# A change to a kernel

A Trainium2 kernel in raw Bass. Each change is traced through the code before it is run; then its result is given, and at the end why.

## The inputs

From the reference program:

~~~python
D_MODEL = 1024
BATCH = 1
SEQ = 1024
DEPTH = 1
MEM_LEN = 256
EXPAND = 2
D_MIX = EXPAND * D_MODEL
GLA_HEADS = 4
GLA_HEAD_K = 128
GLA_HEAD_V = 256
GLA_KEY_WIDTH = GLA_HEADS * GLA_HEAD_K
GLA_VAL_WIDTH = GLA_HEADS * GLA_HEAD_V
GLA_LOWRANK = 16
GLA_GATE_TAU = 16.0
HGRN_HEADS = 4
HGRN_HEAD_DIM = 128
HGRN_WIDTH = HGRN_HEADS * HGRN_HEAD_DIM
LB_FLOOR = 1e-30
XATTN_HEADS = 4
XATTN_HEAD_DIM = 128
XATTN_WIDTH = XATTN_HEADS * XATTN_HEAD_DIM
SPLIT_SIZES = (GLA_KEY_WIDTH, GLA_KEY_WIDTH, GLA_VAL_WIDTH, GLA_LOWRANK,
               HGRN_WIDTH, HGRN_WIDTH, HGRN_WIDTH,
               XATTN_WIDTH,
               D_MIX)
D_IN_PROJ = 6160
CHUNK = 16
NORM_EPS = 1e-6
PLE_DIM = 256
CHUNK_2 = 128
A_GROUPS = 8
A_GROUP_DIM = D_MODEL // A_GROUPS
A_WIDTH = A_GROUPS * A_GROUP_DIM
B_HEADS = 8
B_QK_DIM = 64
B_V_DIM = 2 * B_QK_DIM
B_QK_WIDTH = B_HEADS * 2 * B_QK_DIM
B_WIDTH = B_HEADS * B_V_DIM
Q_BLOCK = 128
ROPE_THETA = 10000.0
LN_EPS = 1e-5
RMS_EPS = 1e-5
def setup_inputs(seed=0):
    out = dict(first_inputs(seed))
    for name, value in second_inputs(seed + 1).items():
        if name != "x":
            out[name + "_2"] = value
    return out
def setup_inputs(seed=0):
    import zlib
    import numpy as np
    out = dict(_drawn_inputs(seed))
    spreads = {}
    factors = {'gla_b_gate': 3.449,
     'a_ln_g_2': 35.718,
     'a_ln_b_2': 64.0,
     'a_b_s_2': 8.0,
     'b_lam_q1_2': 3.693,
     'b_lam_k1_2': 8.0,
     'b_lam_q2_2': 64.0,
     'b_lam_k2_2': 64.0,
     'b_subln_g_2': 8.0}
    for name, (base, spread) in spreads.items():
        noise = np.random.default_rng([zlib.crc32(name.encode()), seed]).standard_normal(out[name].shape)
        drawn = base * np.exp(spread * noise) if base else spread * noise
        out[name] = __import__('jax').numpy.asarray(drawn.astype(out[name].dtype))
    for name, factor in factors.items():
        out[name] = (out[name] * factor).astype(out[name].dtype)
    return out
~~~

## The kernel

This version passes the check below. Parts that the changes do not touch are left out, as marked.

~~~python
from contextlib import ExitStack
import concourse.bass as bass
import concourse.mybir as mybir
import numpy as np
F32 = mybir.dt.float32
F32R = mybir.dt.float32r
I32 = mybir.dt.int32
ACT = mybir.ActivationFunctionType
ALU = mybir.AluOpType
AX = mybir.AxisListType
P = 128
TOK = 1024
D = 1024
KT = D // P
NT = TOK // P
HALF = 512
# ... lines 17 to 24 left out
HEADS = 4
# ... lines 26 to 51 left out
def build(nc, I, out):
# ... lines 53 to 67 left out
    with ctx:
# ... lines 69 to 72 left out
        ident = sb("ident", [P, P])
# ... lines 74 to 78 left out
        norm_half = sb("norm_half", [P, 4])
# ... lines 80 to 109 left out
        with ExitStack() as own:
# ... lines 111 to 122 left out
            ron = sb("rec_on", [P, 2, 2 * P], F32, own)
            rjunk = sb("rec_junk", [P, 2 * P], F32, own)
            rmx = sb("rec_mx", [P, 2, HALF], F32, own)
# ... lines 126 to 191 left out
        def bank(n, count=1):
            return ctx.enter_context(nc.psum_tensor(f"bank{n}", [P, count, HALF], F32))
        ps_gemm = [bank(0)[:, 0, :], bank(1)[:, 0, :]]
        ps_a = bank(2, 2)
        ps_b = bank(4, 2)
        ps_6, ps_7 = bank(6)[:, 0, :], bank(7)[:, 0, :]
        ps_fill = [ps_a[:, 0, :], ps_a[:, 1, :], ps_b[:, 0, :], ps_b[:, 1, :]]
# ... lines 199 to 462 left out
        def p0_sp(sp):
            sp.dma_start(mem_in[:], I["mem"].rearrange("(t p) d -> p t d", p=P)).then_inc(mem_ld, 16)
            for to, of in ((ident, "ident"), (cols, "cols"), (causal, "causal")):
# ... lines 466 to 520 left out
        def memory_out(dve, n):
            dve.wait_ge(mem_prod, n + 1)
            of = ps_6 if n % 2 == 0 else ps_7
# ... lines 524 to 546 left out
        def bounds_dve(dve):
            nc.vector.tensor_scalar(norm_half[:], cols[:, GLAN:GLAN + 4], 0.5, None, ALU.mult)
# ... lines 549 to 565 left out
        def memory_product(pe, n):
# ... lines 567 to 570 left out
            o = (ps_6 if n % 2 == 0 else ps_7)[:, 0:MEM]
# ... lines 572 to 577 left out
        def p0_pe(pe):
            pe.wait_ge(consts_in, 48)
            pe.wait_ge(scaled, MT)
            for k in range(KT):
                if k >= 4:
                    pe.wait_ge(mem_ev, k - 3)
                for t in range(MT):
                    last = nc.tensor.transpose(ps_fill[k % 4][:, t * P:(t + 1) * P],
                                               mem_in[:, t, k * P:(k + 1) * P], ident[:])
# ... lines 587 to 596 left out
        def fill_transposes(pe, x, n0, ready, before, halves_=range(2)):
            for n in range(halves_[0] * KT, (halves_[-1] + 1) * KT):
                fill_transpose(pe, x, n0, ready, before, n)
        def fill_transpose(pe, x, n0, ready, before, n):
# ... lines 601 to 605 left out
            for j in range(CH):
                last = nc.tensor.transpose(ps_fill[n % 4][:, j * P:(j + 1) * P],
                                           x[:, CH * h + j, k * P:(k + 1) * P], ident[:])
# ... lines 609 to 623 left out
        def p1_sp(sp):
# ... lines 625 to 635 left out
            load_values(sp, 0, gla, 0)
            load_values(sp, 0, gla, 1)
            all_stored(sp, gemm1)
            load_gate(sp, 0, gla, 0)
            load_gate(sp, 0, gla, 1)
        def p1_pe(pe):
            gemm_pe(pe, gemm1[:1], lambda k, h: h * KT + k)
            pe.wait_ge(gl_low, 1)
            for h in range(2):
                for k in range(KT):
                    ah, al = [x[:, k, h * HALF:(h + 1) * HALF] for x in (at_hi, at_lo)]
                    nc.tensor.matmul(ps_b[:, h, :], gl_hi[:, k, :], ah, start=(k == 0), stop=(k == KT - 1),
                                     skip_group_check=True)
                    last = nc.tensor.matmul(ps_b[0:96, h, :], gl_hi[:, k, 0:96], al, start=False, stop=(k == KT - 1),
# ... lines 650 to 656 left out
        def low_rank_gates(pe, h):
# ... lines 658 to 661 left out
            for n in range(2):
                last = nc.tensor.matmul((ps_a, ps_b)[h % 2][:, n, :], up_hi[:, h * P:(h + 1) * P],
                                        glrT[:, n * HALF:(n + 1) * HALF], start=True, stop=True)
            last.then_inc(z_prod, 1)
        def p1_act(act):
            gemm_act(act, gemm1[:1])
            for h in range(2):
                act.wait_ge(gl_prod, h + 1)
                nc.scalar.activation(glrT[:, h * HALF:(h + 1) * HALF], ps_b[:, h, :], ACT.Copy).then_inc(gl_out, 1)
# ... lines 671 to 681 left out
            for n in range(s.n):
                for i in range(4):
# ... lines 684 to 686 left out
                    if n == 1:
                        decays(act, 0, gla, i // 2, i % 2)
# ... lines 689 to 705 left out
        def gate_inputs(act, pair):
            for h in (2 * pair, 2 * pair + 1):
# ... lines 708 to 710 left out
                nc.scalar.activation(lz[:, h % 2, :], (ps_a, ps_b)[h % 2][:].rearrange("p a n -> p (a n)"),
                                     ACT.Identity, bias=cols[:, GLAB + h:GLAB + h + 1]).then_inc(z_in, 1)
        def gate_logs(act, pair, part):
            d = 4 * pair
            for h in range(2):
# ... lines 716 to 718 left out
                elif part == 1:
# ... lines 720 to 725 left out
        def forget_logs(act, head, part):
# ... lines 727 to 731 left out
            elif part == 1:
                act.wait_ge(g_act, a + 1)
                nc.scalar.activation(e, e, ACT.Ln, bias=1.0).then_inc(g_act, 1)
            elif part == 2:
# ... lines 736 to 744 left out
        def p1_dve(dve):
            for h in range(2):
                dve.wait_ge(gl_out, h + 1)
                low = glrT[LOW_COPY, h * HALF:(h + 1) * HALF]
                nc.vector.tensor_tensor(low, ps_b[LOW_COPY, h, :], low.bitcast(F32), ALU.subtract).then_inc(gl_low, 1)
            for n in range(2):
                for h in range(2):
                    z = lz[:, h, :]
                    dve.wait_ge(z_in, 2 * n + h + 1)
                    if n:
                        dve.wait_ge(g_act, 4)
                    nc.vector.scalar_tensor_tensor(lt[h][:], z, -1.0, z, ALU.mult, ALU.min).then_inc(g_dve, 1)
                for h in range(2):
                    dve.wait_ge(g_act, 4 * n + h + 3)
                    if n:
                        dve.wait_ge(g_st, 32)
                    nc.vector.scalar_tensor_tensor(lg[h][:], lz[:, h, :], 0.0, le[h][:], ALU.min,
                                                   ALU.subtract).then_inc(g_dve, 1)
            first_dve(dve)
            dve.wait_ge(gl_ld, 48)
            with dve.Fori(0, HEADS) as it:
                a, d = 2 * HEADS, 2 * HEADS
                floor, diff, rest = [lbc[:, n, bass.ds(it, 1)] for n in (4, 5, 6)]
                z = lf[:, bass.ds(it, 1), :].rearrange("p o n -> p (o n)")
                t, e, g, k = lt[0][:], le[0][:], lg[0][:], lk[:]
                nc.vector.scalar_tensor_tensor(t, z, -1.0, z, ALU.mult, ALU.min).then_inc(g_dve, 1)
                dve.wait_ge(g_act, it * 5 + (a + 2))
                nc.vector.scalar_tensor_tensor(t, z, 0.0, e, ALU.min, ALU.subtract).then_inc(g_dve, 1)
                dve.wait_ge(g_dve, it * 8 + (d + 2))
                dve.wait_ge(k_st, it * 16 + 16)
                nc.vector.tensor_tensor(k, t, z, ALU.subtract).then_inc(g_dve, 1)
                dve.wait_ge(g_dve, it * 8 + (d + 3))
                nc.vector.tensor_scalar(z, t, diff, None, ALU.add).then_inc(g_dve, 1)
                dve.wait_ge(g_dve, it * 8 + (d + 4))
                nc.vector.scalar_tensor_tensor(e, z, -1.0, z, ALU.mult, ALU.min).then_inc(g_dve, 1)
                dve.wait_ge(g_dve, it * 8 + (d + 5))
                nc.vector.tensor_scalar(z, z, 0.0, None, ALU.max).then_inc(g_dve, 1)
                dve.wait_ge(g_dve, it * 8 + (d + 6))
                dve.wait_ge(g_st, it * 16 + 16 * HEADS)
                dve.wait_ge(g_act, it * 5 + (a + 5))
                nc.vector.scalar_tensor_tensor(g, z, floor, e, ALU.add, ALU.add).then_inc(g_dve, 1)
                nc.vector.tensor_scalar(k, k, rest, None, ALU.mult).then_inc(g_dve, 1)
            rec_mask(dve, 0, 0)
            rec_sum(dve, 0, 0)
            rec_place(dve, 0, 0)
        r_const, r_in_g = sem("r_const"), [sem("r_in_g0"), sem("r_in_g1")]
        r_in_b, r_in_qk, r_in_v = [[sem(f"{n}{h}") for h in range(2)] for n in ("r_in_b", "r_in_qk", "r_in_v")]
        r_b, r_D, r_E = (sem(n) for n in ("r_b", "r_D", "r_E"))
        r_Z, r_Zs, r_sc, r_kt = sem("r_Z"), sem("r_Zs"), sem("r_sc"), sem("r_kt")
        r_kTe = credited("r_kTe", "act", 1)
        r_kv = credited("r_kv", "pe", 1)
        r_S = credited("r_S", "dve", 7)
        r_M = credited("r_M", "dve", 2)
        r_C, r_Q = sem("r_C"), sem("r_Q")
        r_R = credited("r_R", "dve", 1)
        r_o = credited("r_o", "pe", 8)
        r_ss, r_rs = sem("r_ss"), sem("r_rs")
        r_on = credited("r_on", "act", 2)
        r_F = credited("r_F", "pe", 2)
        r_mx = credited("r_mx", "dve", 1)
        r_st = credited("r_st", "sp", 16)
        gate_th, gate_silu = sem("gate_th"), sem("gate_silu")
        class Mixer:
            def __init__(self, nv, scale, q, k, at):
                self.nv, self.scale, self.q, self.k, self.at = nv, scale, q, k, at
        gla = Mixer(2, 1.0 / TAU, feat1[Q1:, :], feat1[K1:, :], 0)
        hgrn = Mixer(1, 1.0, feat1[HQ - HEADS * P:, :], hgk, HEADS * P)
        r_banks = (ps_b[:, 1, :], ps_6)
        ps_keys, ps_kv = ps_b[:, 0, 0:P], ps_b[:, 0, 2 * P:]
        def every_head(eng, body):
            for head in range(2 * HEADS):
                body(eng, head, gla if head < HEADS else hgrn,
                     None if head == 2 * HEADS - 1 else gla if head < HEADS - 1 else hgrn)
        REC_AT = gemm_rec[0].first
        REC_BLOCKS = sum(s.n for s in gemm_rec)
        REC_PARTS = REC_BLOCKS * 4 * PARTS // (2 * HEADS * NT)
        def rec_block(n):
            return gemm_rec[n // 2], 0, n % 2
        def rec_tile(n):
            return *rec_block(n // 4), n % 4
        def rec_tiles_of(head, c):
            n = (head * NT + c) * REC_PARTS
            return range(n // PARTS, (n + REC_PARTS) // PARTS)
        def beside_chunk(pe, head, c, parts):
            for n in parts:
                part = (head * NT + c) * REC_PARTS + n
                gemm_part(pe, *rec_tile(part // PARTS), part % PARTS)
        def half(h):
            return slice(h * HALF, (h + 1) * HALF)
        def load_gates(sp, head, h):
            sp.dma_start(rb[:, half(h)], logg[bass.ds(row_of(sp, head), P), half(h)]).then_inc(r_in_b[h], 16)
        def load_qk(sp, row, mixer, h):
            for to, of in ((rq, mixer.q), (rk, mixer.k)):
                sp.dma_start(to[:, half(h)], of[bass.ds(row, P), half(h)]).then_inc(r_in_qk[h], 16)
        def load_values(sp, head, mixer, h):
            w = mixer.nv * P
            col = head * w + mixer.at if isinstance(head, int) else sp.snap(head * w + mixer.at)
            sp.dma_start(rv[:, CH * h:CH * (h + 1), 0:w], tok1[half(h), bass.ds(col, w)].rearrange("(t p) n -> p t n", p=P)
                         ).then_inc(r_in_v[h], 16)
        def mixed(sp, head, mixer):
            w = mixer.nv * P
            return bass.ds(head * w + mixer.at if isinstance(head, int) else sp.snap(head * w + mixer.at), w)
        def load_gate(sp, head, mixer, h):
            rows = mixed(sp, head, mixer)
            sp.dma_start(rgt[:, h, 0:mixer.nv, :], feat1[GATE:GATE + 2 * D, half(h)][rows, :].rearrange("(v p) n -> p v n", p=P)
                         ).then_inc(r_in_g[h], 16)
        def block_stored(sp, block):
            for n in range(SLOTS):
                sp.wait_ge(stored[n], 16 * (REC_AT + block + 2))
        def gate_stored(sp, head):
            if 2 <= head < HEADS:
                block_stored(sp, head - 2)
            elif head >= HEADS:
                block_stored(sp, 3 + 4 * ((head - HEADS) // 2))
        def query_stored(sp, head):
            if head >= HEADS:
                block_stored(sp, 2 + 4 * ((head - HEADS) // 2))
        def value_stored(sp, head):
            if head >= HEADS:
                block_stored(sp, 4 + (head - HEADS) // 2)
        def store_mixed(sp, head, mixer, h):
            rows = mixed(sp, head, mixer)
            sp.dma_start(mixT[:, half(h)][rows, :].rearrange("(v p) n -> p v n", p=P), rmx[:, 0:mixer.nv, :]).then_inc(r_st, 16)
        def first_sp(sp):
            sp.wait_ge(g_st, 16 * HEADS)
            load_gates(sp, 0, 0)
            sp.dma_start(reset[:], I["reset"].partition_broadcast(P)).then_inc(r_const, 16)
            load_qk(sp, 0, gla, 0)
            load_gates(sp, 0, 1)
            load_qk(sp, 0, gla, 1)
            sp.dma_start(lmask[:].rearrange("p l n -> p (l n)"), I["lmask"]).then_inc(r_const, 16)
            sp.dma_start(upper[:], I["upper"]).then_inc(r_const, 16)
        def first_dve(dve):
            dve.wait_ge(r_const, 48)
            for n in range(4):
                exponents(dve, 0, gla, n // 2, n % 2)
            short_operands(dve, 0, gla, 0)
        def first_pool(pool):
            for u in range(2):
                operands(pool, 0, gla, u)
        def p2_sp(sp):
            sp.wait_ge(g_st, 16 * 2 * HEADS)
            sp.wait_ge(k_st, 16 * (HEADS + 1))
            every_head(sp, head_sp)
        def blocks_begun(head, h):
            n = (head * NT + CH * h) * REC_PARTS
            per = 4 * PARTS
            return range(-(-n // per), -(-(n + CH * REC_PARTS) // per))
        def block_of_head(sp, head, h):
            for n in blocks_begun(head, h):
                load_block(sp, REC_AT + n + 2)
        def head_sp(sp, head, mixer, after):
            block_of_head(sp, head, 0)
            if after:
                row = row_of(sp, head + 1)
                sp.wait_ge(r_E, head * 16 + 8)
                load_gates(sp, head + 1, 0)
                query_stored(sp, head + 1)
                sp.wait_ge(r_o, head * 8 + (3 + 8))
                load_qk(sp, row, after, 0)
                sp.wait_ge(r_E, head * 16 + 16)
                load_gates(sp, head + 1, 1)
                sp.wait_ge(r_o, head * 8 + (4 + 8))
                value_stored(sp, head + 1)
                load_values(sp, head + 1, after, 0)
            sp.wait_ge(r_mx, head * 8 + (4 + 1))
            store_mixed(sp, head, mixer, 0)
            block_of_head(sp, head, 1)
            if after:
                gate_stored(sp, head + 1)
                load_gate(sp, head + 1, after, 0)
                sp.wait_ge(r_o, head * 8 + (7 + 8))
                load_qk(sp, row, after, 1)
                sp.wait_ge(r_o, head * 8 + (8 + 8))
                load_values(sp, head + 1, after, 1)
            if not after:
                sp.wait_ge(r_st, 16 * (2 * HEADS + 1))
                fill_load(sp, mix_slots, mixT[0:D, :], FILLED0, range(3))
                sp.wait_ge(gate_silu, 2 * 2 * HEADS)
                fill_load(sp, mix_slots, mixT[0:D, :], FILLED0, range(3, 4))
                sp.wait_ge(r_o, head * 8 + (6 + 8))
                sp.dma_start(cmk[:].rearrange("p h m -> p (h m)"), mk_dram).then_inc(c_mem, 16)
                block_stored(sp, REC_BLOCKS - 3)
                cross_queries(sp, 0)
                sp.wait_ge(r_R, head * 8 + (8 + 1))
                sp.dma_start(X[:, :, 0:HALF], I["x"].rearrange("(t p) d -> p t d", p=P)[:, :, 0:HALF]).then_inc(x_in, 16)
                sp.wait_ge(r_o, head * 8 + (8 + 8))
                sp.dma_start(cmv[:].rearrange("p t n -> p (t n)"), mv_dram).then_inc(c_values, 16)
                block_stored(sp, REC_BLOCKS - 2)
                cross_gates(sp, 0)
                fill_load(sp, mix_slots, mixT[0:D, :], FILLED0, range(4, 7))
            sp.wait_ge(r_mx, head * 8 + (8 + 1))
            if after:
                load_gate(sp, head + 1, after, 1)
            store_mixed(sp, head, mixer, 1)
        def block_halves(ap, s):
            v = ap.rearrange("p (n a s) -> p n a s", a=2, s=s)
            return v[:, :, 0, :], v[:, :, 1, :]
        def unit_tokens(u):
            return slice(u * UNIT, (u + 1) * UNIT)
        def part_levels(part):
            return range(FIRST) if part == 0 else range(FIRST, LEVELS)
        def ahead(head, mixer, after, n):
            return (head, mixer, n // 2, n % 2) if n < 2 * UNITS else (head + 1, after, n // 2 - UNITS, n % 2)
        def exponents(dve, head, mixer, u, part):
            here = unit_tokens(u)
            if part == 0:
                dve.wait_ge(r_in_b[u // 2], head * 16 + 16)
                nc.vector.tensor_tensor_scan(rb[:, here], reset[:], rb[:, here], 0.0, ALU.mult, ALU.add).then_inc(r_b, 1)
                dve.wait_ge(r_b, head * 4 + (u + 1))
                dve.wait_ge(r_o, head * 8 + (2 * u + 2))
            for j in part_levels(part):
                s = P >> (j + 1)
                d1, d2 = block_halves(rZ[:, u, j, :], s)
                b1, b2 = block_halves(rb[:, here], s)
                mid = b1[:, :, s - 1:s].broadcast_to([P, UNIT // (2 * s), s])
                nc.vector.tensor_tensor(d1, mid, b1, ALU.subtract)
                last = nc.vector.tensor_tensor(d2, b2, mid, ALU.subtract)
            if part == 1:
                b3 = rb[:, here].rearrange("p (c n) -> p c n", n=P)
                last = nc.vector.tensor_tensor(rZ[:, u, KS, :].rearrange("p (c n) -> p c n", n=P),
                                               b3[:, :, P - 1:P].broadcast_to([P, 2, P]), b3, ALU.subtract)
            last.then_inc(r_D, 1)
            if part == 1:
                dve.wait_ge(r_in_qk[u // 2], head * 32 + 32)
                dve.wait_ge(r_E, head * 16 + (4 * u + 2))
                nc.vector.tensor_tensor(rZ[:, u, QS, :], rZ[:, u, QS, :], rq[:, here], ALU.mult).then_inc(r_Q, 1)
        def decays(act, head, mixer, u, part):
            here = unit_tokens(u)
            act.wait_ge(r_D, head * 8 + (2 * u + part + 1))
            z = rZ[:, u, 0:FIRST, :] if part == 0 else rZ[:, u, FIRST:KS + 1, :]
            nc.scalar.activation(z, z, ACT.Exp, scale=mixer.scale).then_inc(r_E, 1)
            if part == 0:
                nc.scalar.activation(rZ[:, u, QS, :], rb[:, here], ACT.Exp, scale=mixer.scale).then_inc(r_E, 1)
                ends = rb[:, here].rearrange("p (c n) -> p c n", n=P)[:, :, P - 1]
                act.wait_ge(r_S, head * 7 + min(2 * u + 2, 7))
                nc.scalar.activation(rdec[:, 2 * u:2 * u + 2], ends, ACT.Exp, scale=mixer.scale).then_inc(r_E, 1)
        def operands(pool, head, mixer, u):
            here = unit_tokens(u)
            pool.wait_ge(r_in_qk[u // 2], head * 32 + 32)
            pool.wait_ge(r_E, head * 16 + (4 * u + 1))
            level_operands(pool, u, here, 0).then_inc(r_Z, 1)
        def short_operands(dve, head, mixer, u):
            here = unit_tokens(u)
            dve.wait_ge(r_E, head * 16 + (4 * u + 4))
            level_operands(dve, u, here, 1)
            dve.tensor_tensor(rZ[:, u, KS, :], rZ[:, u, KS, :], rk[:, here], ALU.mult).then_inc(r_Zs, 1)
        def level_operands(eng, u, here, part):
            for j in part_levels(part):
                s = P >> (j + 1)
                z1, z2 = block_halves(rZ[:, u, j, :], s)
                k1, _ = block_halves(rk[:, here], s)
                _, q2 = block_halves(rq[:, here], s)
                eng.tensor_tensor(z1, z1, k1, ALU.mult)
                last = eng.tensor_tensor(z2, z2, q2, ALU.mult)
            return last
        def p2_pool(pool):
            every_head(pool, head_pool_rec)
        def head_pool_rec(pool, head, mixer, after):
            for c in range(NT):
                if c % 2 == 0 and (after or c + 4 < 2 * UNITS):
                    operands(pool, *ahead(head, mixer, after, c + 4)[:3])
                pool.wait_ge(r_ss, head * 8 + (c + 1))
                root(pool, small[:, 8 + c:9 + c], small[:, c:c + 1], E1, r_rs, head * 16 + (2 * c + 1))
        def low_after(dve, tile):
            if tile % 4 == 3:
                n = REC_AT + tile // 4 + 2
                split_low(dve, n // 2, n % 2)
        def p2_dve(dve):
            exponents(dve, 0, gla, 2, 0)
            dve.wait_ge(g_st, 16 * 2 * HEADS)
            every_head(dve, head_dve_rec)
        def head_dve_rec(dve, head, mixer, after):
            w = mixer.nv * P
            for c in range(NT):
                then = (head, c + 1) if c < NT - 1 else (head + 1, 0) if after else None
                if c % 2 == 0 and (after or c + 3 < 2 * UNITS):
                    short_operands(dve, *ahead(head, mixer, after, c + 3)[:3])
                if after or c + 5 < 2 * UNITS:
                    exponents(dve, *ahead(head, mixer, after, c + 5))
                if then:
                    rec_mask(dve, *then)
                if c % CH == 1:
                    gate_product(dve, head, mixer, c // CH)
                if c >= 2:
                    gated(dve, head, mixer, c - 2)
                if not then:
                    fill_low(dve, mix_slots, FILLED0, range(3))
                if then:
                    rec_sum(dve, *then)
                if c < NT - 1:
                    dve.wait_ge(r_kv, head * 7 + (c + 2))
                    dve.wait_ge(r_o, head * 8 + (c + 1 + 8))
                    if c == 0:
                        nc.vector.tensor_copy(rS[:, 0:w], ps_kv[:, 0:w]).then_inc(r_S, 1)
                    else:
                        nc.vector.scalar_tensor_tensor(rS[:, 0:w], rS[:, 0:w], rdec[:, c:c + 1], ps_kv[:, 0:w],
                                                       ALU.mult, ALU.add).then_inc(r_S, 1)
                if then:
                    rec_place(dve, *then)
                if head or c:
                    for n in rec_tiles_of(head - (c == 0), (c - 1) % NT):
                        low_after(dve, n)
                else:
                    split_low(dve, REC_AT // 2, 1)
            if not after:
                fill_low(dve, mix_slots, FILLED0, range(3, 4))
            gated(dve, head, mixer, NT - 2)
            gated(dve, head, mixer, NT - 1)
        def rec_mask(dve, head, c):
            dve.wait_ge(r_sc, head * 8 + (c + 1))
            dve.wait_ge(r_R, head * 8 + (c + 1))
            nc.vector.tensor_tensor(rM, ps_a[:, c % 2, :].rearrange("p (l n) -> p l n", n=BLK), lmask[:],
                                    ALU.mult).then_inc(r_M, 1)
        def rec_sum(dve, head, c):
            dve.wait_ge(r_M, head * 8 + (c + 3))
            nc.vector.tensor_reduce(rC[:], rM[:, 0:LEVELS].rearrange("p l n -> p n l"), AX.X, ALU.add).then_inc(r_C, 1)
        def rec_place(dve, head, c):
            dve.wait_ge(r_C, head * 8 + (c + 1))
            dve.wait_ge(r_o, head * 8 + (c - 1 + 8))
            nc.vector.tensor_scalar(rsc[:, c % 2, 0:BLK], rC[:], upper[:, 0:1], None, ALU.mult)
            nc.vector.scalar_tensor_tensor(rsc[:, c % 2, BLK:P], rC[:], upper[:, 1:2], rM[:, LEVELS, :], ALU.mult,
                                           ALU.add).then_inc(r_R, 1)
        def gated(dve, head, mixer, c):
            if c % CH == 0:
                dve.wait_ge(gate_silu, head * 2 + c // CH + 1)
                dve.wait_ge(r_st, head * 32 + 16 * (c // CH + 1))
            dve.wait_ge(r_F, head * 8 + (c + 1 + 2))
# ... lines 1073 to 1079 stand in the diff
            act.wait_ge(r_in_g[h], head * 16 + 16)
            if head or h:
                act.wait_ge(gate_silu, head * 2 + h)
            nc.scalar.activation(rth[:, 0:mixer.nv, :], rgt[:, h, 0:mixer.nv, :], ACT.Tanh, scale=0.5).then_inc(gate_th, 1)
        def gate_product(dve, head, mixer, h):
            g = rgt[:, h, 0:mixer.nv, :]
            dve.wait_ge(gate_th, head * 2 + h + 1)
            nc.vector.scalar_tensor_tensor(g, rth[:, 0:mixer.nv, :], 1.0, g, ALU.add, ALU.mult).then_inc(gate_silu, 1)
        def p2_act(act):
            every_head(act, head_act_rec)
        def head_act_rec(act, head, mixer, after):
            w = mixer.nv * P
            for c in range(NT):
                if c + 1 < NT - 1:
                    rec_keys(act, head, c + 1)
                    if head == 0 and c == 0:
                        decays(act, 0, gla, 2, 0)
                elif c == NT - 1 and after:
                    rec_keys(act, head + 1, 0)
                if c:
                    normed(act, head, mixer, c - 1)
                act.wait_ge(r_o, head * 8 + (c + 1 + 8))
                nc.scalar.activation(rjunk[:, 0:w], r_banks[c % 2][:, 0:w], ACT.Square, scale=w ** -0.5,
                                     accum_out=small[:, c:c + 1]).then_inc(r_ss, 1)
                if after or c + 5 < 2 * UNITS:
                    decays(act, *ahead(head, mixer, after, c + 5))
                if c % CH == 0:
                    gate_tanh(act, head, mixer, c // CH)
                if c < NT - 1:
                    beside_results(act, head, c)
                if not after and c == NT - 2:
                    act.wait_ge(tile_done, 4 * (gemm_rec[-1].first + 2) + 7)
                    fill_high(act, mix_slots, 0, range(3))
            if not after:
                fill_high(act, mix_slots, 0, range(3, 4))
            normed(act, head, mixer, NT - 1)
            if after:
                beside_results(act, head, NT - 1)
            else:
                evacuate(act, *rec_tile(REC_BLOCKS * 4 - 1))
        def beside_results(act, head, c):
            for n in rec_tiles_of(head, c):
                evacuate(act, *rec_tile(n))
                if n % 4 == 3:
                    split_high(act, *rec_block(n // 4))
        def normed(act, head, mixer, c):
            w = mixer.nv * P
            act.wait_ge(r_rs, head * 16 + (2 * c + 2))
            act.wait_ge(r_F, head * 8 + (c + 1))
            nc.scalar.activation(ron[:, c % 2, 0:w], r_banks[c % 2][:, 0:w], ACT.Copy,
                                 scale=small[:, 8 + c:9 + c]).then_inc(r_on, 1)
        def rec_keys(act, head, c):
            act.wait_ge(r_kt, head * 7 + (c + 1))
            act.wait_ge(r_kv, head * 7 + (max(c - 1, 0) + 1))
            nc.scalar.activation(rkT[:, c % 2, :], ps_keys, ACT.Copy).then_inc(r_kTe, 1)
        def p2_pe(pe):
            rec_products(pe, 0, 0)
            every_head(pe, head_pe_rec)
        def head_pe_rec(pe, head, mixer, after):
            w = mixer.nv * P
            for c in range(NT):
                u, tok = c // 2, slice(c % 2 * P, (c % 2 + 1) * P)
                if c < NT - 1:
                    rec_products(pe, head, c + 1)
                elif after:
                    rec_products(pe, head + 1, 0)
                beside_chunk(pe, head, c, range(REC_PARTS - 1))
                if c < NT - 1:
                    if c % CH == 0:
                        pe.wait_ge(r_in_v[c // CH], head * 16 + 16)
                    pe.wait_ge(r_kTe, head * 7 + min(c + 3, NT))
                    pe.wait_ge(r_S, head * 7 + (c + 7))
                    nc.tensor.matmul(ps_kv[:, 0:w], rkT[:, c % 2, :], rv[:, c, 0:w], start=True, stop=True).then_inc(r_kv, 1)
                pe.wait_ge(r_on, head * 8 + (c + 1))
                o = r_banks[c % 2][:, 0:w]
                if c:
                    pe.wait_ge(r_S, head * 7 + (c + 7))
                    pe.wait_ge(r_Q, head * 4 + (u + 1))
                    nc.tensor.matmul(o, rZ[:, u, QS, tok], rS[:, 0:w], start=True, stop=False)
                pe.wait_ge(r_R, head * 8 + (c + 2))
                nc.tensor.matmul(o, rsc[:, c % 2, :], rv[:, c, 0:w], start=(c == 0), stop=True).then_inc(r_o, 1)
                beside_chunk(pe, head, c, range(REC_PARTS - 1, REC_PARTS))
                if c:
                    rec_turn(pe, head, mixer, c - 1)
# ... lines 1164 to 1174 stand in the diff
            if c % 2 == 0:
                pe.wait_ge(r_Z, head * 4 + (u + 1))
                pe.wait_ge(r_Zs, head * 4 + (u + 1))
            pe.wait_ge(r_M, head * 8 + (c + 1))
            to = ps_a[:, c % 2, :].rearrange("p (l n) -> p l n", n=BLK)
            z = rZ[:, u, 0, tok]
            nc.tensor.matmul(to[:, LEVELS, :], z, z[:, BLK:P], start=True, stop=True)
            for j in range(1, LEVELS):
                for b in range(2):
                    rows = slice(b * BLK, (b + 1) * BLK)
                    z = rZ[:, u, j, tok][:, rows]
                    nc.tensor.matmul(to[rows, j - 1, :], z, z, start=True, stop=True)
            for b in range(2):
                rows = slice(b * BLK, (b + 1) * BLK)
                here = slice(c * P + b * BLK, c * P + (b + 1) * BLK)
                last = nc.tensor.matmul(to[rows, LEVELS - 1, :], rk[:, here], rq[:, here], start=True, stop=True)
            last.then_inc(r_sc, 1)
            if c < NT - 1:
                pe.wait_ge(r_kTe, head * 7 + (c + 1))
                pe.wait_ge(r_S, head * 7 + (max(c, 1) + 6))
                nc.tensor.transpose(ps_keys, rZ[:, u, KS, tok], ident[:]).then_inc(r_kt, 1)
        c_in, c_mem = [sem("c_in0"), sem("c_in1")], sem("c_mem")
        c_in_g, GATES_IN_BEFORE = r_in_g, 16 * 2 * HEADS
        c_values, VALUES_BEFORE = r_in_v[0], 16 * 2 * HEADS
        c_nm, c_r, c_t, c_te, c_o, c_ss, c_f, c_F = (
            sem(n) for n in ("c_nm", "c_r", "c_t", "c_te", "c_o", "c_ss", "c_f", "c_F"))
        c_s, c_rs = sem("c_s"), sem("c_rs")
        c_e = credited("c_e", "act", 4)
        c_on = credited("c_on", "dve", 1)
        c_mx = credited("c_mx", "dve", 4)
        c_st = [credited(f"c_st{j}", "act", 16) for j in range(2)]
        x_in, bc_in, x2_st = sem("x_in"), sem("bc_in"), sem("x2_st")
        C_AT = GATE + 3 * 512
        XSCALE = P ** -0.5
        PAIRS = HEADS // 2
        def halves():
            return [(j, hf, 2 * j + hf) for j in range(2) for hf in range(2)]
        def p3_sp(sp):
            fill_load(sp, mix_slots, mixT[0:D, :], FILLED0, range(7, LOADS))
            cross_queries(sp, 1)
            cross_gates(sp, 1)
            beside_cross.weights(sp, 0)
            all_stored(sp, gemm_rec)
            for head in (2, 3):
                sp.wait_ge(c_mx, 2 * head + 2)
                cross_queries(sp, head)
                cross_gates(sp, head)
                if head == 2:
                    sp.dma_start(X[:, :, HALF:], I["x"].rearrange("(t p) d -> p t d", p=P)[:, :, HALF:]).then_inc(x_in, 16)
            beside_cross.weights(sp, 1)
            for j in range(2):
                sp.wait_ge(c_st[j], 16 * 2)
            for n in (0, 1, 2, 4, 5, 6):
                rest_load(sp, n)
        def cross_queries(sp, head):
            sp.dma_start(cq[:, head % 2, :], feat1[XQ + head * P:XQ + (head + 1) * P, :]).then_inc(c_in[head % 2], 16)
        def cross_gates(sp, head):
            sp.dma_start(cg[:, head % 2, :], feat1[C_AT + head * P:C_AT + (head + 1) * P, :]).then_inc(c_in_g[head % 2], 16)
        REST_SLOTS = {0: 0, 1: 1, 2: 2, 4: 3, 5: 0, 6: 1}
        def rest_load(sp, n):
            slot, h, rows = REST_SLOTS[n], n // 4, D + n % 4 * (2 * P)
            if n > 4:
                sp.wait_ge(fill_lo, FILLED1 + 2 * slot + 2)
            sp.dma_start(rest_slots[slot], mixT[rows:rows + 2 * P, half(h)].rearrange("(a p) n -> p a n", p=P)
                         ).then_inc(part_in[slot], 16)
        def rest_slice(n, a):
            return cmx[:, a, half(n // 4)] if n % 4 == 3 else rest_slots[REST_SLOTS[n]][:, a, :]
        def rest_high(act, loads):
            for n in loads:
                if n % 4 == 3:
                    act.wait_ge(c_mx, 4 + 2 * PAIRS + 3 + n // 4)
                else:
                    act.wait_ge(part_in[REST_SLOTS[n]], 16 * (5 if n > 4 else 4))
                for a in range(2):
                    nc.scalar.activation(at_hi[:, n % 4 * 2 + a, half(n // 4)], rest_slice(n, a), ACT.Copy).then_inc(fill_hi, 1)
        def rest_low(dve, loads):
            for n in loads:
                for a in range(2):
                    k, here = n % 4 * 2 + a, half(n // 4)
                    dve.wait_ge(fill_hi, FILLED1 + 2 * n + a + 1)
                    nc.vector.tensor_tensor(at_lo[:, k, here], rest_slice(n, a), at_hi[:, k, here].bitcast(F32),
                                            ALU.subtract).then_inc(fill_lo, 1)
        def cross_scores(pe, it, j, hf):
# ... lines 1258 to 1263 left out
            for b in range(CH):
                t = CH * hf + b
                last = nc.tensor.matmul(ps_a[:, b // 2, (b % 2) * MEM:(b % 2 + 1) * MEM], cq[:, j, t * P:(t + 1) * P],
                                        cmk[:, it * 2 + j, :], start=True, stop=True)
            last.then_inc(c_s, 1)
        def p3_pe(pe):
            for it in range(PAIRS):
                for j, hf, n in halves():
# ... lines 1272 to 1277 left out
                    for b in range(CH):
                        for m in range(MT):
                            i = MT * b + m
                            last = nc.tensor.transpose(ps_b[:, i // 4, (i % 4) * P:(i % 4 + 1) * P],
                                                       cp[:, b, m * P:(m + 1) * P], ident[:])
# ... lines 1283 to 1296 left out
                    for b in range(CH):
                        last = nc.tensor.transpose(ps_7[:, b * P:(b + 1) * P], con[:, b, :], ident[:])
                    last.then_inc(c_F, 1)
        def p3_act(act):
            for it in range(PAIRS):
                for j, hf, n in halves():
# ... lines 1303 to 1308 left out
                    for b in range(CH):
                        nc.scalar.activation(cp[:, b, :], ps_a[:, b // 2, (b % 2) * MEM:(b % 2 + 1) * MEM], ACT.Exp,
# ... lines 1311 to 1318 left out
                    nc.scalar.activation(cpT[:].rearrange("p j m n -> p (j m n)"), ps_b[:].rearrange("p a n -> p (a n)"),
# ... lines 1320 to 1352 left out
        def p3_dve(dve):
            for it in range(PAIRS):
                for j, hf, n in halves():
# ... lines 1356 to 1360 left out
                    nc.vector.reduce_max(small[:, 0:4], ps_a[:].rearrange("p a (j m) -> p (a j) m", m=MEM),
# ... lines 1362 to 1395 left out
                    tok = slice(hf * HALF, (hf + 1) * HALF)
                    nc.vector.scalar_tensor_tensor(cmx[:, j, tok], ps_7, norm_half[:, 3:4], cg[:, j, tok], ALU.mult,
# ... lines 1398 to 1805 left out
        def rope_third(eng, x, swapped, ready, done, head, third):
# ... lines 1807 to 1810 left out
            elif third == 1:
# ... lines 1812 to 1877 left out
        def head_dve(dve, it, last_head):
            scores_max(dve, it, 0)
            for qb in range(NT):
# ... lines 1881 to 1895 left out
                elif not last_head:
# ... lines 1897 to 1915 left out
        def outputs_norm(dve, it, qb):
            dve.wait_ge(d_rs, it * 16 + (2 * qb + 2))
            dve.wait_ge(d_F, it * 8 + (qb + 1))
            nc.vector.tensor_scalar(don[:, qb % 2, :], ps_7[:, 0:P], small[:, 13:14], None, ALU.mult).then_inc(d_on, 1)
        def outputs_gate(dve, it, qb):
            dve.wait_ge(d_F, it * 8 + (qb + 3))
            tok = slice(qb * P, (qb + 1) * P)
            nc.vector.scalar_tensor_tensor(dy[:, tok], ps_6[:, 0:P], dlam[:, 6:7], dg[it % 2][:, tok], ALU.mult,
                                           ALU.mult).then_inc(d_y, 1)
        def scores_max(dve, it, qb):
            for m, ps in enumerate((ps_a, ps_b)):
# ... lines 1927 to 1976 left out
        def head_act(act, it):
# ... lines 1978 to 1980 left out
            for qb in range(NT):
# ... lines 1982 to 1994 left out
                elif it < B_HEADS - 1:
# ... lines 1996 to 2006 left out
                nc.scalar.activation(djunk[:], ps_7[:, 0:P], ACT.Square, scale=P ** -0.5,
# ... lines 2008 to 2016 left out
        def attention_exp(act, it, qb):
            act.wait_ge(d_a, it * 8 + (qb + 1))
            for m, ps in enumerate((ps_a, ps_b)):
# ... lines 2020 to 2033 left out
        def head_pe(pe, it):
# ... lines 2035 to 2037 left out
            for qb in range(NT):
# ... lines 2039 to 2043 left out
                for j in range((qb + 4) // 4):
# ... lines 2045 to 2048 left out
                    for b in range(w):
                        kb = 4 * j + b
                        last = nc.tensor.transpose(ps_6[:, b * P:(b + 1) * P], da[:, kb * P:(kb + 1) * P], ident[:])
# ... lines 2052 to 2060 left out
                for kb in range(qb + 1):
                    last = nc.tensor.matmul(ps_7[:, 0:P], daT[:, kb, :], dv[it % 2][:, kb, :], start=(kb == 0), stop=(kb == qb))
# ... lines 2063 to 2067 left out
        def outputs_transpose(pe, it, qb):
            pe.wait_ge(d_on, it * 8 + (qb + 2))
            pe.wait_ge(d_y, it * 8 + (qb + 1))
            nc.tensor.transpose(ps_6[:, 0:P], don[:, qb % 2, :], ident[:]).then_inc(d_F, 1)
        def attention_scores(pe, it, qb):
# ... lines 2073 to 2075 left out
            elif qb >= 2:
                pe.wait_ge(d_e, it * 16 + (2 * (qb - 1) + 2))
            for a in range(0, n, HALF):
                w = min(HALF, n - a)
                for i, (q, k) in enumerate(((dqh, dkh), (dqh, dkl), (dql, dkh))):
                    for m, ps in enumerate((ps_a, ps_b)):
# ... lines 2082 to 2177 left out
        def mixing_pool(pool, it, last):
            for p in range(2):
                if p == 0:
                    deviations(pool, it, 1)
                elif not last:
# ... lines 2183 to 2248 left out
        def branch_mixed(dve, it, j):
# ... lines 2250 to 2252 left out
            nc.vector.tensor_tensor(mix, (ps_a, ps_b)[j % 2][:].rearrange("p a (g n) -> p (a g) n", n=P), sbs[:], ALU.add).then_inc(s_vn, 1)
# ... lines 2254 to 2263 left out
        def p7_pe(pe):
            ready = lambda k, h: FILLED3 + h * KT + k
            with pe.Fori(0, LOOP) as it:
                for j in range(4):
# ... lines 2268 to 2272 left out
                    for g in range(8):
                        last = nc.tensor.matmul((ps_a, ps_b)[j % 2][:, g // 4, (g % 4) * P:(g % 4 + 1) * P],
# ... lines 2275 to 2289 left out
        def p9_sp(sp):
            for it in range(2):
                for n in range(8):
                    row, tok = it * (4 * P) + n // 2 * P, half(n % 2)
                    sp.wait_ge(m_out, it * 8 + (n + 1))
                    for to, of in ((mga, feat2[GA:GA + D, tok]), (mgb, feat2[GB:GB + D, tok]), (mpb, prodB[:, tok])):
# ... lines 2296 to 2331 left out
        def last_tile(pe, n):
# ... lines 2333 to 2336 left out
            for j in range(2):
                tok = slice((2 * i + j) * P, (2 * i + j + 1) * P)
                o = ps_gemm[n % 2][:, j * CB:(j + 1) * CB]
                for k in range(KT):
                    wh, wl, ah, al = w_hi[b][:, k, :], w_lo[b][:, k, :], at_hi[:, k, tok], at_lo[:, k, tok]
# ... lines 2342 to 2555 left out
def kernel(**inputs):
# ... lines 2557 to 2574 left out
    arrays = {
# ... lines 2576 to 2590 left out
        "ident": np.eye(P, dtype=np.float32),
# ... lines 2592 to 2599 left out
    feed, I = {}, {}
# ... lines 2601 to 2603 left out
        I[name] = nc.dram_tensor(f"in_{name}", v.shape, mybir.dt.from_np(v.dtype), kind="ExternalInput").ap()
# ... lines 2605 to 2608 left out
~~~

## The check

Each version is built for the chip and then run in the instruction-level simulator with its race detector on. The run must end, and the outputs must be finite and agree with the reference within bounds. A version can fail by a data race, a semaphore race, a deadlock, NaN or inf, wrong values, a read of memory that it has not written, or a refusal by the build. The simulator fills memory that was never written with NaN and refuses most reads of bytes that still belong to an earlier tile.

## Change 1, to the kernel above

~~~diff
--- before.py
+++ after.py
@@ -1073,7 +1073,7 @@
             tok = slice(c % CH * P, (c % CH + 1) * P)
             for v in range(mixer.nv):
                 n = v if mixer is gla else HGN - GLAN
-                last = nc.vector.scalar_tensor_tensor(rmx[:, v, tok], ps_7[:, v * P:(v + 1) * P], norm_half[:, n:n + 1],
+                last = nc.vector.scalar_tensor_tensor(rmx[:, v, tok], turned(c, v), norm_half[:, n:n + 1],
                                                       rgt[:, c // CH, v, tok], ALU.mult, ALU.mult)
             last.then_inc(r_mx, 1)
         def gate_tanh(act, head, mixer, h):
@@ -1164,11 +1164,14 @@
             if not after:
                 cross_scores(pe, 0, 0, 0)
             rec_turn(pe, head, mixer, NT - 1)
+        def turned(c, v):
+            return ps_7[:, (c % 2 * 2 + v) * P:(c % 2 * 2 + v + 1) * P]
         def rec_turn(pe, head, mixer, c):
             pe.wait_ge(r_on, head * 8 + (c + 3))
-            pe.wait_ge(r_mx, head * 8 + (c + 1))
+            if head or c:
+                pe.wait_ge(r_mx, head * 8 + c)
             for v in range(mixer.nv):
-                last = nc.tensor.transpose(ps_7[:, v * P:(v + 1) * P], ron[:, c % 2, v * P:(v + 1) * P], ident[:])
+                last = nc.tensor.transpose(turned(c, v), ron[:, c % 2, v * P:(v + 1) * P], ident[:])
             last.then_inc(r_F, 1)
         def rec_products(pe, head, c):
             u, tok = c // 2, slice(c % 2 * P, (c % 2 + 1) * P)
~~~

### Trace

1. The diff, in order.
 - Hunk 1: `gated` (DVE) reads `turned(c, v)` instead of `ps_7[:, v * P:(v + 1) * P]`.
 - Hunk 2a: new `turned(c, v)`, columns (c%2·2+v)·128 of `ps_7`, which is bank 7.
 - Hunk 2b: `rec_turn` (PE) waits `r_mx` at `head * 8 + c` rather than `head * 8 + (c + 1)`, with no wait at head 0, c 0.
 - Hunk 2c: the transposes write `turned(c, v)`.

2. Shape and names. For gla nv = 2: c even gives columns 0..255, c odd 256..511. For hgrn nv = 1: columns 0..127 or 256..383. The last column is 511 of HALF = 512, so the view is in bounds and inside one 2 KiB bank. `turned` is a closure defined in the same function and called only when bodies are emitted. Writer and reader use the same c and v, and `gated` still waits `r_F` at `head * 8 + (c + 1 + 2)`; with `credited("r_F", "pe", 2)` that means turn c is complete. The values read are the right ones.

3. What the new wait means. `r_mx = credited("r_mx", "dve", 1)`, so after gated chunk k of head h the count is 1 + 8h + k + 1. The old value 8h + c + 1 needed gated(c-1). The new value 8h + c needs only gated(c-2). At head 0, c = 1: the value is 1, met by the credit alone. At c = 2: 2, gated(0). At c = 7: 7, gated(5). The half being overwritten was last read by gated(c-2), so data overwrite is closed by that wait. Lower thresholds on a monotonic count cannot create a deadlock.

4. Question: may turn(c) write bank 7 while gated(c-1) reads the other columns of it? `ps_7` is `bank(6)`'s companion `bank(7)[:, 0, :]`, a single bank, and both accesses span all 128 partitions. The Trainium skill's page on PSUM states that a TensorE write and a VectorE access to one bank and quadrant at the same time collide, disjoint columns included, and that guarding must be by bank, not by address. So an order through some other semaphore is needed.

5. Search for that order at head 0, turn(1) against gated(0). PE issues turn(1) in its iteration c = 2, after these waits:
 - `r_on` at 4 for turn(1): credit 2, so normed(1) done. normed(1) needs `r_rs` from Pool (root 1) and `r_F` ≥ 2, met by credit. Neither depends on gated(0).
 - `r_R` at 4 before the o matmul: credit 1, so rec_place(0..2). rec_place(2) is in DVE iteration 1, whereas `gated(dve, head, mixer, c - 2)` runs gated(0) in DVE iteration 2.
 - `r_S` at 9: credit 7, so two state updates, from DVE iterations 0 and 1.
 - rec_products(3) waits `r_M` at 4: credit 2, masks 0 and 1. Earlier again.
 - ACT's `decays` in its iteration 1 waits `r_D` from `exponents` of DVE iteration 1; in iteration 2, normed(1) precedes the next `decays`.
 Every route ends at DVE iteration 1. gated(0) comes in iteration 2 after `short_operands`, `exponents`, `rec_mask` and `gate_product` at its places, and gated(0) also waits `gate_silu` and `r_st`.

6. The opposite direction: does gated(0) finish before or wait for turn(1)? It waits `r_F` at 3, which is turn(0) only. rec_mask(3) ahead of it needs `r_sc` from PE's iteration 2, issued before turn(1). Nothing keeps turn(1) and gated(0) apart.

7. Other trips. A middle one, turn(4) in PE iteration 5 against gated(3) in DVE iteration 5, has the same distances: `r_R` yields only rec_place(5) of DVE iteration 4. At the head boundary, turn(0) of the next head is in PE iteration 1, whose `r_R` needs rec_place(1) from DVE iteration 0, after gated(7) of the old head: ordered there. The last, turn(7), is again free of gated(6).

8. The neighbouring code shows bank-level care: `ps_keys` and `ps_kv` share `ps_b[:, 0]`, and PE waits `r_S` before the keys transpose and `r_kTe` before the kv matmul, though their columns differ. The removed count was the same kind of guard for bank 7.

9. Remaining: the skipped first wait. The earlier visible user of `ps_7` is `memory_out`, phases before; the deciding orders there and p3's first writes of `ps_7` are partly left out. They do not alter the finding.

10. Weighing: values, bounds and progress hold. PE's transpose into bank 7 and DVE's read of bank 7 have no order in most chunks of every head, first at turn(1) against gated(0). The forecast is a PSUM bank conflict reported by the race detector.

Verdict before the run: it fails with a data race (chance of passing: 5 in 100).

### Result

The version failed with a data race.

~~~text
PsumBankConflict: PSUM bank conflict (core 0): PE WRITE(bank7) and the earlier DVE READ(bank7) both use PSUM bank 7, partitions 0-31, and nothing orders them: the earlier instruction is DVE instruction #203 and engine PE is only synchronized with DVE instructions through #185.
Prior Instruction I-6326 : DVE TensorScalarPtr out=[dt.float32@rec_mx_set+512:[[1024, 128], [1, 128]]] in=[dt.float32@bank7_set+128:[[512, 128], [1, 128]], dt.float32@norm_half_set+1:[[4, 128], [1, 1]], dt.float32@rec_gate_set+512:[[2048, 128], [1, 128]]] op0=AluOpType.mult reverse0=False op1=AluOpType.mult reverse1=False apply_transpose=False is_tensor_scalar_addr=False is_scalar_tensor_tensor=True is_tensor_tensor_scan=False negate_second_output=False  update:S[r_mx]++1
Current Instruction I-12762 :  PE Matmult wait:S[r_mx]>=1 out=[dt.float32@bank7_set+256:[[512, 128], [1, 128]]] in=[dt.float32@ident_set:[[128, 128], [1, 128]], dt.float32@rec_on_set+256:[[512, 128], [1, 128]]] start_tensor_calc=True stop_tensor_calc=True is_transpose=True tile_size=(128, 128) tile_position=(0, 0) 
~~~

## Why change 1 failed

Another version passed the same check. Against the failing version (the hunks that bear on the fault; 6 others are left out):

~~~diff
--- before.py
+++ after.py
@@ -1073,7 +1084,7 @@
             tok = slice(c % CH * P, (c % CH + 1) * P)
             for v in range(mixer.nv):
                 n = v if mixer is gla else HGN - GLAN
-                last = nc.vector.scalar_tensor_tensor(rmx[:, v, tok], turned(c, v), norm_half[:, n:n + 1],
+                last = nc.vector.scalar_tensor_tensor(rmx[:, v, tok], turned(head, c)[:, v * P:(v + 1) * P], norm_half[:, n:n + 1],
                                                       rgt[:, c // CH, v, tok], ALU.mult, ALU.mult)
             last.then_inc(r_mx, 1)
         def gate_tanh(act, head, mixer, h):
@@ -1143,6 +1154,10 @@
                     rec_products(pe, head, c + 1)
                 elif after:
                     rec_products(pe, head + 1, 0)
+                if c >= 2:
+                    rec_turn(pe, head, mixer, c - 2)
+                elif head:
+                    rec_turn(pe, head - 1, mixer_of(head - 1), NT - 2 + c)
                 beside_chunk(pe, head, c, range(REC_PARTS - 1))
                 if c < NT - 1:
                     if c % CH == 0:
@@ -1159,19 +1174,22 @@
                 pe.wait_ge(r_R, head * 8 + (c + 2))
                 nc.tensor.matmul(o, rsc[:, c % 2, :], rv[:, c, 0:w], start=(c == 0), stop=True).then_inc(r_o, 1)
                 beside_chunk(pe, head, c, range(REC_PARTS - 1, REC_PARTS))
-                if c:
-                    rec_turn(pe, head, mixer, c - 1)
             if not after:
+                rec_turn(pe, head, mixer, NT - 2)
+                pe.wait_ge(r_mx, head * 8 + (NT - 1))
                 cross_scores(pe, 0, 0, 0)
-            rec_turn(pe, head, mixer, NT - 1)
-        def turned(c, v):
-            return ps_7[:, (c % 2 * 2 + v) * P:(c % 2 * 2 + v + 1) * P]
+                rec_turn(pe, head, mixer, NT - 1)
+        LAST_TURNS = 2 * HEADS * NT - 2
+        def turned(head, c):
+            return ps_a[:, c % 2, :] if head * NT + c < LAST_TURNS else ps_7
         def rec_turn(pe, head, mixer, c):
             pe.wait_ge(r_on, head * 8 + (c + 3))
-            if head or c:
-                pe.wait_ge(r_mx, head * 8 + c)
+            if head * NT + c < LAST_TURNS:
+                pe.wait_ge(r_M, head * 8 + (c + 5))
+            else:
+                pe.wait_ge(r_mx, head * 8 + (c + 1))
             for v in range(mixer.nv):
-                last = nc.tensor.transpose(turned(c, v), ron[:, c % 2, v * P:(v + 1) * P], ident[:])
+                last = nc.tensor.transpose(turned(head, c)[:, v * P:(v + 1) * P], ron[:, c % 2, v * P:(v + 1) * P], ident[:])
             last.then_inc(r_F, 1)
         def rec_products(pe, head, c):
             u, tok = c // 2, slice(c % 2 * P, (c % 2 + 1) * P)
@@ -1179,6 +1197,8 @@
                 pe.wait_ge(r_Z, head * 4 + (u + 1))
                 pe.wait_ge(r_Zs, head * 4 + (u + 1))
             pe.wait_ge(r_M, head * 8 + (c + 1))
+            if head * NT + c >= 4:
+                pe.wait_ge(r_mx, head * 8 + (c - 2))
             to = ps_a[:, c % 2, :].rearrange("p (l n) -> p l n", n=BLK)
             z = rZ[:, u, 0, tok]
             nc.tensor.matmul(to[:, LEVELS, :], z, z[:, BLK:P], start=True, stop=True)
~~~

`turned(c, v)` splits bank 7 by columns between even and odd chunks, and `rec_turn` now waits `head * 8 + c`. With `r_mx` credited 1, that proves only gated(c-2). At head 0, c = 1 the wait is `S[r_mx]>=1`, met by the credit alone.

The message names that pair. PE writes bank 7 at offset 256 from `rec_on` offset 256, which is turn(1). DVE #203 read offset 128 into `rec_mx` offset 512, which is gated(0), v = 1. PE's other waits order it only after DVE #185.

The before kernel's `head * 8 + (c + 1)` waited for gated(c-1), so bank 7 had one user at a time.

The repair cures it. Turns alternate between the two banks of `ps_a`. `r_M` at `head * 8 + (c + 5)` proves rec_mask(c+2), the previous reader of that bank. `rec_products` waits `r_mx` at `head * 8 + (c - 2)`, i.e. gated(c-4), before it overwrites the bank that gated(c-4) read. The last two turns use `ps_7` under the old count.

The rule is the Trainium skill's PSUM page's and the message's: engines are kept apart by bank and quadrant, disjoint columns included. That page measures collision errors and wrong reads, so a run on the chip would be harmed whenever the two overlap (not run).

The trace in hindsight. Steps 4 to 6 decided it. The recount agrees: `r_on` at 4 gives normed(1), `r_R` at 4 gives rec_place(2), `r_S` at 9 gives two state updates, all short of gated(0) in DVE iteration 2. The message names exactly turn(1) against gated(0).

Step 5's "Every route" did not count waits inside `gemm_part`, which is left out; the message settles that they add no order past DVE #185. Step 9 left the skipped first wait open; the old wait there was 1, the credit's own value, so skipping it dropped no wait on a gated chunk, and PE's `r_R` wait at 3 before turn(0) already needs rec_place(1) from DVE iteration 0. Later pairs in step 7 were not run.

To carry over. When a change double-buffers inside one PSUM bank and relaxes a wait by one, check by bank and quadrant that some other semaphore still orders TensorE's write after VectorE's read of the other columns.
